# A change to a kernel

A Trainium2 kernel in Tile. Each change is traced through the code before it is run; then its result is given, and at the end why.

## The inputs

From the reference program:

~~~python
D_MODEL = 2048
BATCH = 1
SEQ = 512
DEPTH = 1
CHUNK = 64
D_MIX = D_MODEL
D_HGRN = D_MIX // 2
HGRN_HEAD_DIM = 128
HGRN_HEADS = D_HGRN // HGRN_HEAD_DIM
D_SSM = D_MIX - D_HGRN
SSM_HEAD_DIM = 64
SSM_HEADS = D_SSM // SSM_HEAD_DIM
SSM_GROUPS = 4
SSM_HPG = SSM_HEADS // SSM_GROUPS
SSM_STATE = 128
SSM_CONV = 4
SSM_CONV_DIM = D_SSM + 2 * SSM_GROUPS * SSM_STATE
D_IN_PROJ = 4 * D_HGRN + D_SSM + SSM_CONV_DIM + SSM_HEADS
D_FF = 5632
FFN_CONV = 3
N_MOD = 6
EPS = 1e-6
DT_MIN = 1e-3
DT_MAX = 1e-1
A_MIN = 1.0
A_MAX = 16.0
kernel_name = 'hybrid_hgrn2_ssd_convffn_adaln'
_first_inputs = setup_inputs
_narrow_inputs = setup_inputs
~~~

The reference program's inputs, by name, type and shape:

~~~text
x: float32 [1, 512, 2048]
c: float32 [1, 2048]
w_mod: float32 [1, 2048, 12288]
b_mod: float32 [1, 12288]
norm1_w: float32 [1, 2048]
w_in: float32 [1, 2048, 7184]
hgrn_lb: float32 [2, 1024]
hgrn_gnorm_w: float32 [1, 1024]
ssd_conv_w: float32 [1, 4, 2048]
ssd_conv_b: float32 [1, 2048]
ssd_dt_bias: float32 [1, 16]
ssd_a_log: float32 [1, 16]
ssd_d: float32 [1, 16]
ssd_norm_w: float32 [1, 1024]
w_out: float32 [1, 2048, 2048]
norm2_w: float32 [1, 2048]
ffn_w_up: float32 [1, 2048, 11264]
ffn_conv_w: float32 [1, 3, 11264]
ffn_conv_b: float32 [1, 11264]
ffn_w_down: float32 [1, 5632, 2048]
final_norm_w: float32 [2048]
~~~

## The kernel

This version passes the check below. Parts that the changes do not touch are left out, as marked.

~~~python
from contextlib import ExitStack
import concourse.bass as bass
from concourse import mybir
from concourse._compat import with_exitstack
from concourse.masks import make_identity
F32 = mybir.dt.float32
F32R = mybir.dt.float32r
I8 = mybir.dt.int8
AF = mybir.ActivationFunctionType
ALU = mybir.AluOpType
PSUM = bass.MemoryType.PSUM
P = 128
S = 512
NT = S // P
D = 2048
KT = D // P
DH = 1024
HEADS = 8
GROUPS = 4
HPG = 4
HD = 64
DFF = 5632
NF = DFF // P
EPS = 1e-6
C_Q, C_F, C_V, C_G, C_Z, C_X, C_B, C_C, C_DT = 0, 1024, 2048, 3072, 4096, 5120, 6144, 6656, 7168
SEGMENTS = ((0, 0, 2), (1, 0, 2), (2, 0, 4), (1, 2, 6), (0, 2, 8), (2, 4, 10), (1, 6, 12), (None, 0, 16),
            (2, 10, 16), (0, 8, 16), (1, 12, 16))
LEVELS = (1, 2, 4, 8, 16, 32, 64)
# ... lines 29 to 35 left out
):
# ... lines 37 to 40 left out
    cst = ctx.enter_context(tc.tile_pool(name="cst", bufs=1))
    big = ctx.enter_context(tc.tile_pool(name="big", bufs=15))
    wst = ctx.enter_context(tc.tile_pool(name="wst", bufs=5))
    modp = ctx.enter_context(tc.tile_pool(name="modp", bufs=2))
    tmp = ctx.enter_context(tc.tile_pool(name="tmp", bufs=9))
    sml = ctx.enter_context(tc.tile_pool(name="sml", bufs=3))
    psa = ctx.enter_context(tc.tile_pool(name="psa", bufs=6, space=PSUM))
    psm = ctx.enter_context(tc.tile_pool(name="psm", bufs=2, space=PSUM))
    uid = [0]
    def nm(s):
        uid[0] += 1
        return f"{s}_{uid[0]}"
    def E(dtype=F32, name="e", tag="e"):
        return big.tile([P, 2048], dtype, tag=tag, name=nm(name), bufs={"e": 13, "y": 2, "a": 2}[tag])
    def T(name="t", dtype=F32):
        return tmp.tile([P, 512], dtype, tag="t", name=nm(name))
    wide = [0]
    def ACC(name="acc"):
        if wide[0]:
            wide[0] += 1
            if wide[0] % 8 in (0, 1):
                return MIS(name)
        return psa.tile([P, 512], F32, tag="acc", name=nm(name))
    def MIS(name="mis"):
        return psm.tile([P, 512], F32, tag="mis", name=nm(name))
    def SM(cols, name="s"):
        return sml.tile([P, cols], F32, tag=f"s{cols}", name=nm(name))
    def CT(shape, name, dtype=F32):
        return cst.tile(shape, dtype, tag=name, name=name)
    V, A, G, PE = nc.vector, nc.scalar, nc.gpsimd, nc.tensor
    def bc(ap, shape):
        return ap.unsqueeze(len(ap.shape)).broadcast_to(shape)
    ident = CT([P, P], "ident")
    make_identity(nc, ident)
    ones = CT([P, P], "ones")
    V.memset(ones, 1.0)
    tri = CT([P, P], "tri")
    G.affine_select(out=tri, in_=ones, pattern=[[1, P]], base=0, channel_multiplier=-1,
                    compare_op=ALU.is_ge, fill=0.0)
    tri64 = CT([P, P], "tri64")
    V.tensor_copy(out=tri64, in_=tri)
    V.memset(tri64[0:64, 64:128], 0.0)
    suf = CT([P, P], "suf")
    G.affine_select(out=suf, in_=ones, pattern=[[-1, P]], base=-1, channel_multiplier=1,
                    compare_op=ALU.is_ge, fill=0.0)
    l1m = CT([P, P], "l1m")
    V.memset(l1m, 0.0)
    V.tensor_copy(out=l1m[0:64, 0:64], in_=suf[0:64, 0:64])
    V.tensor_scalar(out=l1m[64:128, 64:128], in0=tri[64:128, 64:128], scalar1=-1.0, scalar2=None, op0=ALU.mult)
    expo = CT([P, 32], "expo")
    V.memset(expo, -0.5)
    def vec_rows(parts, name, q=nc.gpsimd):
        rows = T(name + "r")
        r = 0
        for ap, k in parts:
            q.dma_start(out=rows[r:r + k, 0:P], in_=ap)
            r += k
        return rows, r, name
    def vec_t(rows, n, name):
        ps = MIS()
        PE.transpose(out=ps[:, 0:n], in_=rows[0:n, 0:P], identity=ident[0:n, 0:n])
        t = CT([P, n], name)
        V.tensor_copy(out=t, in_=ps[:, 0:n])
        return t
    def r1(ap):
        return ap.rearrange("o (r p) -> (o r) p", p=P)
    def r2(ap):
        return ap.rearrange("o w (r p) -> (o w r) p", p=P)
    rows_c = vec_rows([(r1(c), KT)], "cT", nc.sync)
    cT = vec_t(*rows_c)
    csig = SM(KT)
    A.activation(out=csig, in_=cT, func=AF.Sigmoid)
    V.tensor_tensor(out=cT, in0=cT, in1=csig, op=ALU.mult)
    def wchunk(dram, k0, nk, pieces):
        raw = wst.tile([P, 2, 512], F32, tag="raw", name=nm("raw"))
        hi = wst.tile([P, 2, 512], F32R, tag="hi", name=nm("whi"), bufs=2)
        lo = wst.tile([P, 2, 512], F32R, tag="lo", name=nm("wlo"), bufs=2)
        o = w = 0
        parts = []
        for c0, n in pieces:
# ... lines 121 to 123 left out
            if n < P:
                shp = [P, nk, HD // n, n]
                parts.append((hi[:, 0:nk, o:o + HD].rearrange("p k (r n) -> p k r n", n=n),
                              hi[:, 0:nk, o + HD:o + P].rearrange("p k (r n) -> p k r n", n=n),
                              raw[:, 0:nk, o:o + n].unsqueeze(2).broadcast_to(shp)))
            else:
                w = o + n
            o += n
        if w:
            parts.insert(0, (hi[:, 0:nk, 0:w], lo[:, 0:nk, 0:w], raw[:, 0:nk, 0:w]))
        with tc.high_priority(offset=600):
            for h_, l_, r_ in parts:
                A.copy(out=h_, in_=r_)
                V.tensor_tensor(out=l_, in0=r_, in1=h_.bitcast(F32), op=ALU.subtract)
        return hi, lo
    def mm3(ps, lh, ll, rh, rl, first, last):
        PE.matmul(out=ps, lhsT=lh, rhs=rh, start=first, stop=False)
        PE.matmul(out=ps, lhsT=lh, rhs=rl, start=False, stop=False)
        PE.matmul(out=ps, lhsT=ll, rhs=rh, start=False, stop=last)
    modT = CT([P, 80], "modT")
    MCOL = {0: 0, 1: 16, 3: 32, 4: 48, 2: 64}
    def mod_unit(part, j4):
        acc = modp.tile([P, 512], F32, tag="macc", name=nm("macc"))
        c0 = part * D + j4 * 512
        last = None
        for q in range(9):
            if q < 8:
                m = wst.tile([P, 2, 512], F32, tag="raw", name=nm("m"))
                nc.sync.dma_start(out=m, in_=wmod[q * 256:(q + 1) * 256, c0:c0 + 512].rearrange(
                    "(k p) n -> p k n", p=P))
            for k in range(2 if q else 0):
                kt = 2 * q - 2 + k
                if kt == 0:
                    V.tensor_scalar(out=acc, in0=last[:, k, :], scalar1=cT[:, kt:kt + 1], scalar2=None, op0=ALU.mult)
                else:
                    V.scalar_tensor_tensor(out=acc, in0=last[:, k, :], scalar=cT[:, kt:kt + 1], in1=acc,
                                           op0=ALU.mult, op1=ALU.add)
            last = m
            if q < 8:
                yield
        ps = MIS()
        if part == 5:
            PE.matmul(out=ps, lhsT=ones, rhs=acc, start=True, stop=True)
            g = gates[part][:, j4 * 512:(j4 + 1) * 512]
            V.tensor_tensor(out=g, in0=g, in1=ps, op=ALU.add)
        else:
            for i in range(4):
                PE.matmul(out=ps[:, i:i + 1], lhsT=acc[:, i * P:(i + 1) * P], rhs=ones[:, 0:1], start=True, stop=True)
            k = 4 * j4
            o = MCOL[part] + k
            V.tensor_tensor(out=modT[:, o:o + 4], in0=ps[:, 0:4], in1=bT[:, part * 16 + k:part * 16 + k + 4],
                            op=ALU.add)
            if part == 4:
                V.scalar_tensor_tensor(out=modT[:, o:o + 4], in0=modT[:, o:o + 4], scalar=1.0, in1=n2T[:, k:k + 4],
                                       op0=ALU.add, op1=ALU.mult)
        yield
    bg = []
    rate, credit = [0], [0]
    def tick(n=None):
        credit[0] += rate[0] if n is None else n
        while credit[0] >= 1:
            credit[0] -= 1
            while bg:
                if next(bg[0], "end") == "end":
                    bg.pop(0)
                else:
                    break
    def mod_pair(j2):
        acc = modp.tile([P, 512], F32, tag="macc", name=nm("macc"))
        for q in range(8):
            m = wst.tile([P, 2, 512], F32, tag="raw", name=nm("m"))
# ... lines 195 to 206 left out
        with tc.high_priority(offset=3000 if j2 else 0):
# ... lines 208 to 218 left out
    def gate_tile(part):
        g = E(name="gate", tag="a")
        nc.scalar.dma_start(out=g, in_=b_mod[0, part * D:(part + 1) * D].partition_broadcast(P))
        gates[part] = g
    def rstd_of(ssq, n, width):
        ms = SM(n, "ms")
        V.tensor_scalar(out=ms, in0=ssq, scalar1=1.0 / width, scalar2=EPS, op0=ALU.mult, op1=ALU.add)
        r = SM(n, "rstd")
        G.tensor_tensor(out=r, in0=ms, in1=expo[:, 0:n], op=ALU.pow)
        return r
    def rstd_bcast(rs):
        ps = MIS()
        for t in range(NT):
            PE.matmul(out=ps[:, t * P:(t + 1) * P], lhsT=rs[:, t:t + 1].broadcast_to([P, P]), rhs=ident,
                      start=True, stop=True)
        return ps
    def transposed_one(src, dst, k0, t, evac, ps, n=4):
        for j in range(n):
            PE.transpose(out=ps[:, j * P:(j + 1) * P], in_=src[:, (k0 + j) * P:(k0 + j + 1) * P], identity=ident)
        o = dst.rearrange("p (j s) -> p j s", j=4)[:, k0 % 4:k0 % 4 + n, t * P:(t + 1) * P]
        i = ps[:, 0:n * P].rearrange("p (j s) -> p j s", j=n)
        if evac % 2:
            A.copy(out=o, in_=i)
        else:
            V.tensor_copy(out=o, in_=i)
    def modulate(src, kt, rb, a, sh, hi, lo):
        t = T("hm")
        V.scalar_tensor_tensor(out=t, in0=src, scalar=a, in1=rb, op0=ALU.mult, op1=ALU.mult)
        A.activation(out=hi, in_=t, func=AF.Identity, bias=sh)
        V.scalar_tensor_tensor(out=lo, in0=t, scalar=sh, in1=hi.bitcast(F32), op0=ALU.add, op1=ALU.subtract)
    xs_ = [E(name="x") for _ in range(NT)]
    xT = [E(name="xT", tag="a" if q == 3 else "e") for q in range(4)]
    def x_load(t):
        nc.sync.dma_start(out=xs_[t], in_=xd[t * P:(t + 1) * P, :])
    xr = {}
    def x_rstd(t):
        ssq = SM(1, "ssq")
        A.activation(out=xbc[t].rearrange("p b s -> p (b s)"), in_=xs_[t], func=AF.Square, accum_out=ssq)
        ms = SM(1, "ms")
        xr[t] = r = SM(1, "rstd")
        A.activation(out=ms, in_=ssq, func=AF.Copy, scale=1.0 / D, bias=EPS)
        G.tensor_tensor(out=r, in0=ms, in1=expo[:, 0:1], op=ALU.pow)
    def x_norm(t):
        A.activation(out=xs_[t], in_=xs_[t], func=AF.Copy, scale=xr[t])
        for q in range(4):
            transposed_one(xs_[t], xT[q], 4 * q, t, q < 3, ACC())
# ... lines 265 to 267 left out
    def h_slot(kt):
        q, j = divmod(kt, 4)
        if j == 0:
            htiles[q] = (E(F32R, "hhi"), E(F32R, "hlo"))
        hi, lo = htiles[q]
        hhi[kt], hlo[kt] = hi[:, j * 512:(j + 1) * 512], lo[:, j * 512:(j + 1) * 512]
    def make_h1(kt):
        h_slot(kt)
        src = xT[kt // 4][:, (kt % 4) * 512:(kt % 4 + 1) * 512]
        t = T("hm")
        A.activation(out=t, in_=src, func=AF.Identity, scale=modT[:, 16 + kt:17 + kt], bias=modT[:, kt:kt + 1])
        A.copy(out=hhi[kt], in_=t)
        V.tensor_tensor(out=hlo[kt], in0=t, in1=hhi[kt].bitcast(F32), op=ALU.subtract)
    def make_h2(kt, src, rb):
        h_slot(kt)
        modulate(src, kt, rb, modT[:, 48 + kt:49 + kt], modT[:, 32 + kt:33 + kt], hhi[kt], hlo[kt])
    ytile = []
    def yv(t):
        return ytile[t // 2].rearrange("p (t f) -> p t f", t=2)[:, t % 2, :]
    xbc = {}
    def ssd_block(ps, g, which):
        ch = {0: 2 * g, 1: 2 * g + 1, 2: 8 + g, 3: 12 + g}[which]
        y = T("cy")
        A.activation(out=y, in_=ps, func=AF.Identity, scale=cwT[:, 48 + ch:49 + ch], bias=cbT[:, ch:ch + 1])
        for k in (1, 2, 3):
            V.scalar_tensor_tensor(out=y[:, k:], in0=ps[:, :S - k], scalar=cwT[:, (3 - k) * 16 + ch:(3 - k) * 16 + ch + 1],
                                   in1=y[:, k:], op0=ALU.mult, op1=ALU.add)
        A.activation(out=xbc[g][:, which, :], in_=y, func=AF.Silu)
    drm = ctx.enter_context(tc.tile_pool(name="drm", bufs=1, space=bass.MemoryType.DRAM))
    acrow = drm.tile([64, P], F32, tag="acrow", name="acrow")
# ... lines 298 to 300 left out
    e3 = CT([P, 3, 64], "e3")
    def ssd_dt(src):
        pt = MIS()
        for t in range(NT):
            PE.transpose(out=pt[:, t * P:(t + 1) * P], in_=src[:, t * P:(t + 1) * P], identity=ident)
        xb, e, z, z2, p = (T(s_)[:, 0:64] for s_ in ("xb", "en", "zz", "z2", "pp"))
        def c4(t_):
            return t_.rearrange("p (c h) -> p c h", c=4)
        V.tensor_tensor(out=c4(xb), in0=c4(pt)[:, :, 0:16], in1=dtb.unsqueeze(1).broadcast_to([P, 4, 16]), op=ALU.add)
        V.tensor_tensor(out=c4(xb), in0=c4(pt)[:, :, 64:80], in1=c4(xb), op=ALU.add)
        V.scalar_tensor_tensor(out=e, in0=xb, scalar=-1.0, in1=xb, op0=ALU.mult, op1=ALU.min)
        A.activation(out=e, in_=e, func=AF.Exp)
        V.tensor_scalar(out=z, in0=e, scalar1=2.0, scalar2=None, op0=ALU.add)
        V.reciprocal(out=z, in_=z)
        V.tensor_tensor(out=z, in0=z, in1=e, op=ALU.mult)
        V.tensor_tensor(out=z2, in0=z, in1=z, op=ALU.mult)
        V.tensor_scalar(out=p, in0=z2, scalar1=1.0 / 19, scalar2=None, op0=ALU.mult)
        for k in (17, 15, 13, 11, 9, 7, 5, 3):
            V.scalar_tensor_tensor(out=p, in0=p, scalar=1.0 / k, in1=z2, op0=ALU.add, op1=ALU.mult)
        V.scalar_tensor_tensor(out=p, in0=p, scalar=1.0, in1=z, op0=ALU.add, op1=ALU.mult)
        V.tensor_scalar(out=xb, in0=xb, scalar1=0.0, scalar2=None, op0=ALU.max)
        V.scalar_tensor_tensor(out=dtt, in0=p, scalar=2.0, in1=xb, op0=ALU.mult, op1=ALU.add)
        V.tensor_tensor(out=c4(dta), in0=c4(dtt), in1=an.unsqueeze(1).broadcast_to([P, 4, 16]), op=ALU.mult)
        pc = MIS()
        for i, m in enumerate((tri, suf, ones, tri64, l1m)):
            PE.matmul(out=pc[:, i * 64:(i + 1) * 64], lhsT=m, rhs=dta, start=True, stop=True)
        A.activation(out=e3.rearrange("p a b -> p (a b)"), in_=pc[:, 0:192], func=AF.Exp)
        V.tensor_scalar(out=negb[:, :, :, 0].rearrange("p h c -> p c h"),
                        in0=pc[:, 192:256].rearrange("p (c h) -> p c h", h=16),
                        scalar1=-1.0, scalar2=None, op0=ALU.mult)
        V.tensor_copy(out=negb[:, :, :, 1].rearrange("p h c -> p c h"),
                      in_=pc[:, 256:320].rearrange("p (c h) -> p c h", h=16))
        pr = MIS()
        PE.matmul(out=pr[0:64, 0:P], lhsT=dta, rhs=tri64, start=True, stop=True)
        ar = T("acr")
        V.tensor_copy(out=ar[0:64, 0:P], in_=pr[0:64, 0:P])
        nc.gpsimd.dma_start(out=acrow, in_=ar[0:64, 0:P])
    def ssd_mix(g):
# ... lines 339 to 342 left out
        dt3 = dtt.rearrange("p (c h) -> p c h", h=16)
        hs = slice(4 * g, 4 * g + 4)
        if not ytile:
            ytile.extend([E(name="y", tag="y"), E(name="y", tag="y")])
# ... lines 347 to 349 left out
        def ycols(cp):
            return ytile[cp].rearrange("p (t f) -> p t f", t=2)[:, :, g * 256:(g + 1) * 256]
        def h4(ap):
            return ap.rearrange("p c (h f) -> p c h f", h=4)
        ps = MIS()
        for t in range(NT):
            PE.matmul(out=ps[:, t * P:(t + 1) * P], lhsT=xb[:, 2, t * P:(t + 1) * P],
                      rhs=xb[:, 3, t * P:(t + 1) * P], start=True, stop=True)
            yield 0
        cbm = T("cbm")
        V.tensor_tensor(out=cbm.rearrange("p (c t) -> p c t", c=4), in0=ps.rearrange("p (c t) -> p c t", c=4),
                        in1=tri.unsqueeze(1).broadcast_to([P, 4, P]), op=ALU.mult)
        mt = {}
        def decay(h):
            hh = 4 * g + h
            m = mt[h] = T("mm")
            nc.gpsimd.dma_start(out=m.rearrange("p (c t) -> p c t", c=4),
                                in_=acrow.rearrange("(c h) t -> h c t", h=16)[hh].partition_broadcast(P))
            m8 = m.rearrange("p (a t) -> p a t", a=8)
            V.tensor_tensor(out=m8, in0=m8, in1=bc(negb[:, hh, :, :].rearrange("p c b -> p (c b)"), [P, 8, 64]),
                            op=ALU.add)
            V.tensor_scalar(out=m, in0=m, scalar1=0.0, scalar2=None, op0=ALU.min)
            A.activation(out=m, in_=m, func=AF.Exp)
            V.tensor_tensor(out=m, in0=m, in1=cbm, op=ALU.mult)
        decay(0)
        for cp in range(2):
            ps = MIS()
            for cc in range(2):
                for b in range(2):
                    t = 2 * cp + cc
                    PE.transpose(out=ps[:, cc * 256 + b * P:cc * 256 + (b + 1) * P], in_=xb[:, b, t * P:(t + 1) * P],
                                 identity=ident)
                    yield 0
            xv = ps.rearrange("p (c h f) -> p c h f", c=2, h=4)
            shp = [P, 2, 4, HD]
            c2 = slice(2 * cp, 2 * cp + 2)
            V.tensor_tensor(out=h4(xdt[:, c2, :]), in0=xv, in1=bc(dt3[:, c2, hs], shp), op=ALU.mult)
            V.tensor_tensor(out=h4(ycols(cp)), in0=xv,
                            in1=bc(dskip[:, hs].unsqueeze(1).broadcast_to([P, 2, 4]), shp), op=ALU.mult)
            V.tensor_tensor(out=h4(xdec[:, c2, :]), in0=h4(xdt[:, c2, :]), in1=bc(dec[:, c2, hs], shp), op=ALU.mult)
        bt = xb[:, 2, :].rearrange("p (c n) -> p c n", c=4)
        ps = MIS()
        for t in range(NT):
            PE.transpose(out=ps[:, t * P:(t + 1) * P], in_=xb[:, 2, t * P:(t + 1) * P], identity=ident)
            yield 0
        A.copy(out=bt, in_=ps.rearrange("p (c f) -> p c f", c=4))
        yield 3
        hst = []
        pst = None
        for cch in range(3):
            if cch % 2 == 0:
                pst = MIS()
            pc = pst[:, (cch % 2) * 256:(cch % 2 + 1) * 256]
            PE.matmul(out=pc, lhsT=bt[:, cch, :], rhs=xdec[:, cch, :], start=True, stop=True)
            yield 0
            hn = xb[:, cch // 2, (cch % 2) * 256:(cch % 2 + 1) * 256]
            if cch == 0:
                V.tensor_copy(out=hn, in_=pc)
            else:
                V.tensor_tensor(out=hn.rearrange("p (h f) -> p h f", h=4), in0=hst[-1].rearrange("p (h f) -> p h f", h=4),
                                in1=bc(cdb[:, cch, hs], [P, 4, HD]), op=ALU.mult)
                V.tensor_tensor(out=hn, in0=hn, in1=pc, op=ALU.add)
            hst.append(hn)
        for h in range(4):
            if h < 3:
                decay(h + 1)
            ps = MIS()
            for cch in range(4):
                PE.matmul(out=ps[:, cch * HD:(cch + 1) * HD], lhsT=mt[h][:, cch * P:(cch + 1) * P],
                          rhs=xdt[:, cch, h * HD:(h + 1) * HD], start=True, stop=True)
                yield 0
            for cp in range(2):
                yh = ycols(cp)[:, :, h * HD:(h + 1) * HD]
                V.tensor_tensor(out=yh, in0=yh, in1=ps[:, cp * 128:(cp + 1) * 128].rearrange("p (t f) -> p t f", t=2),
                                op=ALU.add)
            if h < 3:
                ps = MIS()
                cch = h + 1
                PE.matmul(out=ps[:, 0:256], lhsT=xb[:, 3, cch * P:(cch + 1) * P], rhs=hst[h], start=True, stop=True)
                t = T("yo")[:, 0:256]
                V.tensor_tensor(out=t.rearrange("p (h f) -> p h f", h=4),
                                in0=ps[:, 0:256].rearrange("p (h f) -> p h f", h=4),
                                in1=bc(eac[:, cch, hs], [P, 4, HD]), op=ALU.mult)
                yo = yv(cch)[:, g * 256:(g + 1) * 256]
                V.tensor_tensor(out=yo, in0=yo, in1=t, op=ALU.add)
                yield 0
    otile = []
    vtiles = {}
    orstd = CT([P, 8, 4], "orstd")
    def ov(t):
        return otile[t // 2].rearrange("p (t f) -> p t f", t=2)[:, t % 2, :]
    def hgrn_f(ps, h, f, k):
        A.activation(out=f, in_=ps, func=AF.Sigmoid)
        V.tensor_scalar(out=f, in0=f, scalar1=omlT[:, h:h + 1], scalar2=lbT[:, h:h + 1], op0=ALU.mult, op1=ALU.add)
        A.activation(out=k, in_=ps, func=AF.Sigmoid, scale=-1.0)
        V.tensor_scalar(out=k, in0=k, scalar1=omlT[:, h:h + 1], scalar2=None, op0=ALU.mult)
    def hgrn_q(ps):
        q = T("q")
        A.activation(out=q, in_=ps, func=AF.Sigmoid)
        V.tensor_tensor(out=q, in0=q, in1=ps, op=ALU.mult)
        return q
    def hgrn_mix(h, f, k, q):
        vt = vtiles[h // 4].rearrange("p (c n) -> p c n", c=4)[:, :, (h % 4) * P:(h % 4 + 1) * P]
        ps = MIS()
        for cch in range(4):
            sl = slice(cch * P, (cch + 1) * P)
            PE.matmul(out=ps[:, sl], lhsT=k[:, sl], rhs=q[:, sl], start=True, stop=True)
            yield 0
        att = T("att")
        V.tensor_tensor(out=att.rearrange("p (c t) -> p c t", c=4), in0=ps.rearrange("p (c t) -> p c t", c=4),
                        in1=ident.unsqueeze(1).broadcast_to([P, 4, P]), op=ALU.mult)
        V.tensor_tensor(out=q, in0=q, in1=f, op=ALU.mult)
        yield 2
        tcur = f
        for lv in LEVELS:
            nb = S // (2 * lv)
            ps = MIS()
            npc = P // (2 * lv)
            qv = q.rearrange("p (b two j) -> p b two j", two=2, j=lv)
            kv = k.rearrange("p (b two j) -> p b two j", two=2, j=lv)
            for cch in range(4):
                PE.matmul(out=ps[:, cch * 64:(cch + 1) * 64], lhsT=k[:, cch * P:(cch + 1) * P],
                          rhs=qv[:, cch * npc:(cch + 1) * npc, 1, :], start=True, stop=True)
                if cch < 3:
                    yield 0
            tv = tcur.rearrange("p (b two) -> p b two", two=2)
            V.tensor_tensor(out=qv[:, :, 1, :], in0=qv[:, :, 1, :], in1=bc(tv[:, :, 0], [P, nb, lv]), op=ALU.mult)
            V.tensor_tensor(out=kv[:, :, 0, :], in0=kv[:, :, 0, :], in1=bc(tv[:, :, 1], [P, nb, lv]), op=ALU.mult)
            av = att.rearrange("p (b two j) -> p b two j", two=2, j=lv)[:, :, 1, :]
            V.copy_predicated(out=av, mask=lmask[lv].rearrange("p (b j) -> p b j", j=lv),
                              data=ps[:, 0:256].rearrange("p (b j) -> p b j", j=lv))
            V.tensor_tensor(out=tv[:, :, 0], in0=tv[:, :, 0], in1=tv[:, :, 1], op=ALU.mult)
            tcur = tv[:, :, 0]
            yield 2
        kt_ = T("Kt")[:, 0:3 * P]
        ps = MIS()
        for cch in range(3):
            PE.transpose(out=ps[:, cch * P:(cch + 1) * P], in_=k[:, cch * P:(cch + 1) * P], identity=ident)
            yield 0
        A.copy(out=kt_, in_=ps[:, 0:3 * P])
        yield 1
        ps = MIS()
        for cch in range(3):
            sl = slice(cch * P, (cch + 1) * P)
            PE.matmul(out=ps[:, sl], lhsT=kt_[:, sl], rhs=vt[:, cch, :], start=True, stop=True)
            yield 0
        st = T("st")
        V.tensor_copy(out=st[:, 0:P], in_=ps[:, 0:P])
        for cch in (1, 2):
            V.scalar_tensor_tensor(out=st[:, cch * P:(cch + 1) * P], in0=st[:, (cch - 1) * P:cch * P],
                                   scalar=tcur[:, cch:cch + 1], in1=ps[:, cch * P:(cch + 1) * P],
                                   op0=ALU.mult, op1=ALU.add)
        po = MIS()
        for cch in range(4):
            sl = slice(cch * P, (cch + 1) * P)
            PE.matmul(out=po[:, sl], lhsT=att[:, sl], rhs=vt[:, cch, :], start=True, stop=(cch == 0))
            yield 0
            if cch > 0:
                PE.matmul(out=po[:, sl], lhsT=q[:, sl], rhs=st[:, (cch - 1) * P:cch * P], start=False, stop=True)
                yield 0
        if not otile:
            otile.extend([E(name="o"), E(name="o")])
        for cp in range(2):
            A.copy(out=otile[cp].rearrange("p (t f) -> p t f", t=2)[:, :, h * P:(h + 1) * P],
                   in_=po[:, cp * 256:(cp + 1) * 256].rearrange("p (t f) -> p t f", t=2))
        sq = SM(4, "osq")
        for cch in range(4):
            junk = SM(P, "junk")
            A.activation(out=junk, in_=ov(cch)[:, h * P:(h + 1) * P], func=AF.Square, accum_out=sq[:, cch:cch + 1])
        r = rstd_of(sq, 4, P)
        V.tensor_copy(out=orstd[:, h, :], in_=r)
    active, waiting = [], []
    def small(n=1):
        for g_ in active:
            g_[1] -= 1
        for _ in range(n):
            while len(active) < 2 and waiting:
                active.append([waiting.pop(0), 0])
            for g_ in active:
                if g_[1] <= 0:
                    active.remove(g_)
                    w = next(g_[0], None)
                    if w is not None:
                        g_[1] = w
                        active.append(g_)
                    break
    def drain():
        while active or waiting:
            small()
    def feat_group(pieces, blocks, chunk_src=win, kts=range(0, KT, 2), accs=None, span=(0, KT),
                   rhs=None, kk_in=False):
        accs = accs or [ACC() for _ in blocks]
        rh, rl = rhs or (hhi, hlo)
        for k0 in kts:
            hi, lo = wchunk(chunk_src, k0, 2, pieces)
            tick()
            nb = len(blocks)
            for it in range(2 * nb):
                kk, b = (it % 2, it // 2) if kk_in else divmod(it, nb)
                kt = k0 + kk
                a_, b_ = accs[b], blocks[b]
                lh, ll = hi[:, kk, b_], lo[:, kk, b_]
                if pieces[0][1] < P:
                    PE.matmul(out=a_, lhsT=lh, rhs=rh[kt], start=kt == span[0], stop=False)
                    PE.matmul(out=a_, lhsT=lh, rhs=rl[kt], start=False, stop=kt == span[1] - 1)
                else:
                    mm3(a_, lh, ll, rh[kt], rl[kt], kt == span[0], kt == span[1] - 1)
                small()
        return accs
    def tok_group(dram, c0, lhi, llo, order, w=512, before=None, kk_in=False):
        accs = [ACC()[:, 0:w] for _ in range(NT)]
        n = len(order)
        for i in range(0, n, 2):
            if before:
                before(order[i])
            hi, lo = wchunk(dram, order[i], 2, [(c0, w)])
            tick()
            for it in range(2 * NT):
                kk, t = (it % 2, it // 2) if kk_in else divmod(it, NT)
                kt = order[i] + kk
                ts = slice(t * P, (t + 1) * P)
                mm3(accs[t], lhi[kt][:, ts], llo[kt][:, ts], hi[:, kk, 0:w], lo[:, kk, 0:w],
                    i + kk == 0, i + kk == n - 1)
                small()
        return accs
    def bl(i):
        return slice(i * P, (i + 1) * P)
    lmask = {}
    def level_masks():
        one8 = tmp.tile([P, 256], I8, tag="t", name="one8")
        V.memset(one8, 1)
        for h in LEVELS:
            nb = P // (2 * h)
            m = CT([P, 256], f"lm{h}", I8)
            G.affine_select(out=m, in_=one8, pattern=[[0, 4], [-2 * h, nb], [0, h]], base=0,
                            channel_multiplier=1, compare_op=ALU.is_ge, fill=0.0)
            G.affine_select(out=m, in_=m, pattern=[[0, 4], [2 * h, nb], [0, h]], base=h - 1,
                            channel_multiplier=-1, compare_op=ALU.is_ge, fill=0.0)
            lmask[h] = m
    sets = {
        0: [([(C_X, 256), (C_B, P), (C_C, P)], [(0, 0), (0, 1), (0, 2), (0, 3)]),
            ([(C_X + 256, 256)], [(1, 0), (1, 1)])],
        1: [([(C_X + 512, 256), (C_B + 2 * P, P), (C_C + 2 * P, P)], [(2, 0), (2, 1), (2, 2), (2, 3)]),
            ([(C_B + P, P), (C_C + P, P)], [(1, 2), (1, 3)])],
        2: [([(C_X + 768, 256), (C_B + 3 * P, P), (C_C + 3 * P, P)], [(3, 0), (3, 1), (3, 2), (3, 3)]),
            ([(C_DT, 16)], [None])],
    }
    for g in range(4):
        xbc[g] = E(name="xbc").rearrange("p (b s) -> p b s", b=4)
    dtraw = T("dtraw")
    steps = [(p, q) for p in range(8) for q in range(9)]
    gens = [mod_pair(p) for p in range(8)]
    def advance(p, q=8):
        while steps and steps[0] <= (p, q):
            next(gens[steps.pop(0)[0]], None)
    for t in range(NT):
        x_load(t)
    rows_1 = vec_rows([(r1(b_mod), 96), (r1(norm1_w), 16), (r1(norm2_w), 16)], "p1", nc.sync)
    for t in range(NT):
        x_rstd(t)
        x_norm(t)
        advance(0, 2 * t + 1)
    p1 = vec_t(*rows_1)
    bT, n1T, n2T = p1[:, 0:96], p1[:, 96:112], p1[:, 112:128]
    advance(0, 8)
    rows_2 = vec_rows([(r1(hgrn_gnorm_w), 8), (r1(ssd_norm_w), 8), (r2(ssd_conv_w), 64), (r1(ssd_conv_b), 16),
                       (hgrn_lb.rearrange("l (r p) -> (l r) p", p=P), 16)], "p2")
    level_masks()
    seen = set()
    n_piece = 0
    def v_group(grp):
        accs = tok_group(win, C_V + 512 * grp, hhi, hlo, list(range(KT)), before=lambda kt: advance(*divmod(9 + 2 * kt + 45, 9)) if not grp else None)
        vt = E(name="v")
        vtiles[grp] = vt
        for t in range(NT):
            A.copy(out=vt[:, t * 512:(t + 1) * 512], in_=accs[t])
    for st, k0, k1 in SEGMENTS:
        if k0 == 2 and st == 1:
            p2 = vec_t(*rows_2)
            gnT, snT, cwT, cbT = p2[:, 0:8], p2[:, 8:16], p2[:, 16:80], p2[:, 80:96]
            lb0, lb1 = p2[:, 96:104], p2[:, 104:112]
            lmx = SM(8)
            V.tensor_tensor(out=lmx, in0=lb0, in1=lb1, op=ALU.max)
            lbT, omlT = CT([P, 8], "lbT"), CT([P, 8], "omlT")
            le0, le1 = SM(8), SM(8)
            V.tensor_tensor(out=le0, in0=lb0, in1=lmx, op=ALU.subtract)
            V.tensor_tensor(out=le1, in0=lb1, in1=lmx, op=ALU.subtract)
            A.activation(out=le0, in_=le0, func=AF.Exp)
            A.activation(out=le1, in_=le1, func=AF.Exp)
            V.tensor_tensor(out=le1, in0=le1, in1=le0, op=ALU.add)
            V.reciprocal(out=le1, in_=le1)
            V.tensor_tensor(out=lbT, in0=le0, in1=le1, op=ALU.mult)
            V.tensor_scalar(out=omlT, in0=lbT, scalar1=-1.0, scalar2=1.0, op0=ALU.mult, op1=ALU.add)
            rows_h = T("ph")[:, 0:48]
            for i, ap in enumerate((ssd_dt_bias, ssd_a_log, ssd_d)):
                nc.gpsimd.dma_start(out=rows_h[:, 16 * i:16 * i + 16], in_=ap[0].partition_broadcast(P))
            dtb, an, dskip = (CT([P, 16], s_) for s_ in ("dtb", "an", "dskip"))
            V.tensor_copy(out=dtb, in_=rows_h[:, 0:16])
            V.tensor_copy(out=dskip, in_=rows_h[:, 32:48])
            A.activation(out=an, in_=rows_h[:, 16:32], func=AF.Exp)
            V.tensor_scalar(out=an, in0=an, scalar1=-1.0, scalar2=None, op0=ALU.mult)
        if st is None:
            v_group(0)
            continue
        accs = [[ACC() for _ in b] for _, b in sets[st]]
        for ka in range(k0, k1, 2):
            advance(ka // 2)
            for (pieces, blocks), ac in zip(sets[st], accs):
                feat_group(pieces, [bl(i) for i in range(len(blocks))], kts=[ka], accs=ac, span=(k0, k1))
            n_piece += 1
            tgt = n_piece * 7 // 2
            advance(*divmod(9 + tgt, 9))
        for (_, blocks), ac in zip(sets[st], accs):
            for b_, a_ in zip(blocks, ac):
                src, d_ = (a_, dtraw) if b_ is None else (a_, xbc[b_[0]][:, b_[1], :])
                if st not in seen:
                    A.copy(out=d_, in_=src)
                else:
                    V.tensor_tensor(out=d_, in0=d_, in1=src, op=ALU.add)
                if k1 == KT and b_ is not None:
                    ssd_block(d_, *b_)
        if k1 == KT and st == 2:
            ssd_dt(dtraw)
        seen.add(st)
    for g in (0, 3, 2, 1):
        waiting.append(ssd_mix(g))
    v_group(1)
    bg.extend(mod_unit(4, j) for j in range(4))
    for pr in range(4):
        h0 = 2 * pr
        rate[0] = 0.5
        accs = feat_group([(C_F + P * h0, 256), (C_Q + P * h0, 256)], [bl(i) for i in range(4)])
        fkt = E(name="FK", tag="a").rearrange("p (a s) -> p a s", a=4)
        for i in range(2):
            f_, k_ = fkt[:, 2 * i, :], fkt[:, 2 * i + 1, :]
            hgrn_f(accs[i], h0 + i, f_, k_)
            waiting.append(hgrn_mix(h0 + i, f_, k_, hgrn_q(accs[2 + i])))
    bg.extend([mod_unit(2, j) for j in range(4)] + [mod_unit(3, j) for j in range(4)])
    rate[0] = 1.5
    for j in range(2):
        accs = tok_group(win, C_Z + 512 * j, hhi, hlo, list(range(KT)))
        ysq = SM(8, "ysq")
        for t in range(NT):
            sg = T("zs")
            A.activation(out=sg, in_=accs[t], func=AF.Silu)
            yo = yv(t)[:, j * 512:(j + 1) * 512]
            V.tensor_tensor(out=yo, in0=yo, in1=sg, op=ALU.mult)
            for i in range(2):
                A.activation(out=sg[:, 0:256], in_=yo[:, i * 256:(i + 1) * 256], func=AF.Square,
                             accum_out=ysq[:, 2 * t + i:2 * t + i + 1])
        r = rstd_of(ysq, 8, 256)
        for t in range(NT):
            yo = yv(t)[:, j * 512:(j + 1) * 512]
            for i in range(2):
# ... lines 704 to 707 left out
    def make_mix(kt):
        q, j = divmod(kt, 4)
        if q not in mt_:
            mt_[q] = (E(F32R, "mhi"), E(F32R, "mlo"))
        hi, lo = mt_[q][0][:, j * 512:(j + 1) * 512], mt_[q][1][:, j * 512:(j + 1) * 512]
        mhi[kt], mlo[kt] = hi, lo
        src, col, w = (ov, kt, gnT[:, kt:kt + 1]) if kt < 8 else (yv, kt - 8, snT[:, kt - 8:kt - 7])
        ps = MIS()
        for t in range(NT):
            PE.transpose(out=ps[:, t * P:(t + 1) * P], in_=src(t)[:, col * P:(col + 1) * P], identity=ident)
        A.activation(out=hi, in_=ps, func=AF.Copy, scale=w)
        V.scalar_tensor_tensor(out=lo, in0=ps, scalar=w, in1=hi.bitcast(F32), op0=ALU.mult, op1=ALU.subtract)
    for j in range(2):
        accs = tok_group(win, C_G + 512 * j, hhi, hlo, list(range(KT)))
        if j:
            drain()
        for kt in range(8 + 4 * j, 12 + 4 * j):
            make_mix(kt)
        for t in range(NT):
            sg = T("gs")
            A.activation(out=sg, in_=accs[t], func=AF.Silu)
            for i in range(4):
                h = 4 * j + i
                o = ov(t)[:, h * P:(h + 1) * P]
                V.scalar_tensor_tensor(out=o, in0=o, scalar=orstd[:, h, t:t + 1], in1=sg[:, i * P:(i + 1) * P],
                                       op0=ALU.mult, op1=ALU.mult)
    order = list(range(8, 16)) + list(range(0, 8))
    for kt in range(8):
        make_mix(kt)
    x1 = []
    for t in range(NT):
        x1t = E(name="x1")
        nc.sync.dma_start(out=x1t, in_=xd[t * P:(t + 1) * P, :])
        x1.append(x1t)
    x1T = []
    for q in range(4):
        x1T.append(E(name="x1T", tag=("y", "y", "a", "e")[q]))
    ssq2 = E(name="ssq2", tag="a")[:, 0:512]
    def x1f(kt):
        return x1T[kt // 4][:, (kt % 4) * 512:(kt % 4 + 1) * 512]
    def turn_x(kt):
        ps = MIS()
        for t in range(NT):
            PE.transpose(out=ps[:, t * P:(t + 1) * P], in_=x1[t][:, kt * P:(kt + 1) * P], identity=ident)
            yield 0
        A.copy(out=x1f(kt), in_=ps)
    def turn_x1(q, t, bank):
        ps = bank()
        for j in range(4):
            PE.transpose(out=ps[:, j * P:(j + 1) * P], in_=x1f(4 * q + j)[:, t * P:(t + 1) * P], identity=ident)
            yield 0
        A.copy(out=x1[t][:, q * 512:(q + 1) * 512], in_=ps)
    waiting.extend(turn_x(kt) for kt in range(KT))
    for n in range(4):
        accs = feat_group([(512 * n, 512)], [bl(i) for i in range(4)], chunk_src=wout, kts=order[::2], span=(8, 8),
                          rhs=(mhi, mlo), kk_in=True)
        with tc.high_priority(offset=2000 if n == 3 else 0):
            for i in range(4):
                kt = 4 * n + i
                V.scalar_tensor_tensor(out=x1f(kt), in0=accs[i], scalar=modT[:, 64 + kt:65 + kt], in1=x1f(kt),
                                       op0=ALU.mult, op1=ALU.add)
                if kt == 0:
                    A.activation(out=ssq2, in_=x1f(kt), func=AF.Square)
                else:
                    sq = T("sq")
                    A.activation(out=sq, in_=x1f(kt), func=AF.Square)
                    V.tensor_tensor(out=ssq2, in0=ssq2, in1=sq, op=ALU.add)
        if n == 0:
            waiting.extend(turn_x1(0, t, MIS) for t in range(NT))
        if n == 2:
            drain()
    tick(99)
    with tc.high_priority(offset=2000):
        ps = MIS()
        for t in range(NT):
            PE.matmul(out=ps[:, t:t + 1], lhsT=ssq2[:, t * P:(t + 1) * P], rhs=ones[:, 0:1], start=True, stop=True)
        ssqs = SM(4, "ssq")
        V.tensor_copy(out=ssqs, in_=ps[:, 0:4])
        rb = rstd_bcast(rstd_of(ssqs, 4, D))
    for q in range(1, 4):
        for t in range(NT):
            for _ in turn_x1(q, t, ACC):
                pass
    for kt in range(KT):
        make_h2(kt, x1T[kt // 4][:, (kt % 4) * 512:(kt % 4 + 1) * 512], rb)
    fcw = CT([P, 3 * 2 * NF], "fcw")
    fcb = CT([P, 2 * NF], "fcb")
    fw = r2(ffn_conv_w)
    for i in range(3):
        rows = T("fr")
        nc.scalar.dma_start(out=rows[0:2 * NF, 0:P], in_=fw[i * 2 * NF:(i + 1) * 2 * NF, :])
        ps = MIS()
        PE.transpose(out=ps[:, 0:2 * NF], in_=rows[0:2 * NF, 0:P], identity=ident[0:2 * NF, 0:2 * NF])
        V.tensor_copy(out=fcw[:, i * 2 * NF:(i + 1) * 2 * NF], in_=ps[:, 0:2 * NF])
    rows = T("fr")
    nc.scalar.dma_start(out=rows[0:2 * NF, 0:P], in_=r1(ffn_conv_b))
    ps = MIS()
    PE.transpose(out=ps[:, 0:2 * NF], in_=rows[0:2 * NF, 0:P], identity=ident[0:2 * NF, 0:2 * NF])
    V.tensor_copy(out=fcb, in_=ps[:, 0:2 * NF])
# ... lines 807 to 811 left out
    def conv3(ps, ch):
        y = T("fy")
        A.activation(out=y, in_=ps, func=AF.Identity, scale=fcw[:, 4 * NF + ch:4 * NF + ch + 1], bias=fcb[:, ch:ch + 1])
        V.scalar_tensor_tensor(out=y[:, 1:], in0=ps[:, :S - 1], scalar=fcw[:, 2 * NF + ch:2 * NF + ch + 1], in1=y[:, 1:],
                               op0=ALU.mult, op1=ALU.add)
        V.scalar_tensor_tensor(out=y[:, 2:], in0=ps[:, :S - 2], scalar=fcw[:, ch:ch + 1], in1=y[:, 2:],
                               op0=ALU.mult, op1=ALU.add)
        return y
    def up(u):
        f0 = 2 * u
        accs = feat_group([(f0 * P, 256), (DFF + f0 * P, 256)], [bl(0), bl(2), bl(1), bl(3)], chunk_src=wup, kk_in=True)
# ... lines 823 to 832 left out
    def down(p):
        for q in range(4):
            accs = tok_group(wdn, q * 512, ahi, alo, list(range(4 * p, 4 * p + 4)), kk_in=True)
            cs = slice(q * 512, (q + 1) * 512)
            for t in range(NT):
                m = T("g2")
                V.tensor_tensor(out=m, in0=accs[t], in1=gates[5][:, cs], op=ALU.mult)
                V.tensor_tensor(out=x1[t][:, cs], in0=x1[t][:, cs], in1=m, op=ALU.add)
    def down_last(p):
        whi, wlo = [], []
        for q in range(4):
            whi.append(E(F32R, "dhi").rearrange("p (k n) -> p k n", k=4))
            wlo.append(E(F32R, "dlo").rearrange("p (k n) -> p k n", k=4))
            for h in range(2):
                raw = wst.tile([P, 2, 512], F32, tag="raw", name=nm("raw"))
# ... lines 848 to 884 left out
    NP = NF // 4
# ... lines 886 to 896 left out
_INS = ['x', 'c', 'w_mod', 'b_mod', 'norm1_w', 'w_in', 'hgrn_lb', 'hgrn_gnorm_w', 'ssd_conv_w', 'ssd_conv_b',
        'ssd_dt_bias', 'ssd_a_log', 'ssd_d', 'ssd_norm_w', 'w_out', 'norm2_w', 'ffn_w_up', 'ffn_conv_w',
        'ffn_conv_b', 'ffn_w_down', 'final_norm_w']
_OUTS = [((1, 512, 2048), 'float32')]
def kernel(**inputs):
# ... lines 902 to 907 left out
    for name in _INS:
        a = _np.ascontiguousarray(inputs[name])
        arrays[f"in_{name}_dram"] = a
        args.append(nc.dram_tensor(f"in_{name}_dram", a.shape, mybir.dt.from_np(a.dtype), kind="ExternalInput").ap())
    for i, (shape, dtype) in enumerate(_OUTS):
        import numpy as np
        args.append(nc.dram_tensor(f"out_{i}_dram", shape, mybir.dt.from_np(np.dtype(dtype)), kind="ExternalOutput").ap())
# ... lines 915 to 919 left out
~~~

## The check

Each version is built for the chip and then run in the instruction-level simulator with its race detector on. The run must end, and the outputs must be finite and agree with the reference within bounds. A version can fail by a data race, a semaphore race, a deadlock, NaN or inf, wrong values, a read of memory that it has not written, or a refusal by the build. The simulator fills memory that was never written with NaN and refuses most reads of bytes that still belong to an earlier tile. Tile gives a tile its slot at its first write; tiles of one tag take their slots in the order in which the code first writes them, while other ready work may be reordered; a deadlock over slots is found when the kernel is built. The race detector takes semaphore waits and drains, with what follows from them, as order. Queue order serves between TensorE's matmuls and transposes, except in the row-tile case below; on another engine it does not order a compute instruction's write after an earlier compute instruction's read, whatever the distance. It also counts as data races, when nothing orders them, two engines on one PSUM bank and 32-partition quadrant, reads included; two matmuls from different row tiles of one tiling mode into one bank and quadrant; and two Pool instructions in which different Q7 cores both read or both write the same 16 partitions, the cores being counted from each operand's start partition. A wait on an engine's compute instruction covers its earlier compute instructions. Most reads of SBUF or PSUM bytes last written under another tensor's name are refused, padding included.

## Change 1, to the kernel above

~~~diff
--- before.py
+++ after.py
@@ -72,6 +72,8 @@
         return ap.unsqueeze(len(ap.shape)).broadcast_to(shape)
     ident = CT([P, P], "ident")
     make_identity(nc, ident)
+    flip = CT([P, P], "flip")
+    V.tensor_copy(out=flip, in_=ident[:, ::-1])
     ones = CT([P, P], "ones")
     V.memset(ones, 1.0)
     tri = CT([P, P], "tri")
@@ -438,15 +440,31 @@
     orstd = CT([P, 8, 4], "orstd")
     def ov(t):
         return otile[t // 2].rearrange("p (t f) -> p t f", t=2)[:, t % 2, :]
+    def slot(cch):
+        return slice((cch % 2 * 2 + cch // 2) * P, (cch % 2 * 2 + cch // 2 + 1) * P)
+    def in_slots(dst, src):
+        d = dst.rearrange("p (e c s) -> p e c s", e=2, c=2)
+        i = src.rearrange("p (c e s) -> p c e s", e=2, c=2)
+        return ((d[:, 0, :, :], i[:, :, 0, :]), (d[:, 1, :, ::-1], i[:, :, 1, :]))
+    def halves(t, lv, second, inner=None, base=0, pairs=2):
+        a = t[:, 0:S]
+        es = S // 2 - lv if second else S // 2 + lv
+        inner = [1, lv] if inner is None else inner
+        dims = [list(a.ap[0]), [es, 2], [2 * lv, pairs * P // (2 * lv)]] + [inner]
+        return bass.AP(tensor=a.tensor, offset=a.offset + base + (lv if second else 0), ap=dims)
     def hgrn_f(ps, h, f, k):
-        A.activation(out=f, in_=ps, func=AF.Sigmoid)
+        for o, i in in_slots(f, ps):
+            A.activation(out=o, in_=i, func=AF.Sigmoid)
         V.tensor_scalar(out=f, in0=f, scalar1=omlT[:, h:h + 1], scalar2=lbT[:, h:h + 1], op0=ALU.mult, op1=ALU.add)
-        A.activation(out=k, in_=ps, func=AF.Sigmoid, scale=-1.0)
+        for o, i in in_slots(k, ps):
+            A.activation(out=o, in_=i, func=AF.Sigmoid, scale=-1.0)
         V.tensor_scalar(out=k, in0=k, scalar1=omlT[:, h:h + 1], scalar2=None, op0=ALU.mult)
     def hgrn_q(ps):
         q = T("q")
-        A.activation(out=q, in_=ps, func=AF.Sigmoid)
-        V.tensor_tensor(out=q, in0=q, in1=ps, op=ALU.mult)
+        for o, i in in_slots(q, ps):
+            A.activation(out=o, in_=i, func=AF.Sigmoid)
+        for o, i in in_slots(q, ps):
+            V.tensor_tensor(out=o, in0=o, in1=i, op=ALU.mult)
         return q
     def hgrn_mix(h, f, k, q):
         vt = vtiles[h // 4].rearrange("p (c n) -> p c n", c=4)[:, :, (h % 4) * P:(h % 4 + 1) * P]
@@ -460,31 +478,28 @@
                         in1=ident.unsqueeze(1).broadcast_to([P, 4, P]), op=ALU.mult)
         V.tensor_tensor(out=q, in0=q, in1=f, op=ALU.mult)
         yield 2
-        tcur = f
         for lv in LEVELS:
-            nb = S // (2 * lv)
+            kk = T("kk")[:, 0:256]
+            A.copy(out=kk.rearrange("p (b e j) -> p e b j", e=2, j=lv), in_=halves(k, lv, False))
             ps = MIS()
-            npc = P // (2 * lv)
-            qv = q.rearrange("p (b two j) -> p b two j", two=2, j=lv)
-            kv = k.rearrange("p (b two j) -> p b two j", two=2, j=lv)
-            for cch in range(4):
-                PE.matmul(out=ps[:, cch * 64:(cch + 1) * 64], lhsT=k[:, cch * P:(cch + 1) * P],
-                          rhs=qv[:, cch * npc:(cch + 1) * npc, 1, :], start=True, stop=True)
-                if cch < 3:
+            for pr in range(2):
+                o = ps[:, 0:256].rearrange("p (e c b j) -> p e c b j", e=2, c=2, j=lv)[:, :, pr, :, :]
+                PE.matmul(out=o, lhsT=kk[:, pr * P:(pr + 1) * P], rhs=halves(q, lv, True, base=pr * P, pairs=1),
+                          start=True, stop=True)
+                if pr == 0:
                     yield 0
-            tv = tcur.rearrange("p (b two) -> p b two", two=2)
-            V.tensor_tensor(out=qv[:, :, 1, :], in0=qv[:, :, 1, :], in1=bc(tv[:, :, 0], [P, nb, lv]), op=ALU.mult)
-            V.tensor_tensor(out=kv[:, :, 0, :], in0=kv[:, :, 0, :], in1=bc(tv[:, :, 1], [P, nb, lv]), op=ALU.mult)
-            av = att.rearrange("p (b two j) -> p b two j", two=2, j=lv)[:, :, 1, :]
-            V.copy_predicated(out=av, mask=lmask[lv].rearrange("p (b j) -> p b j", j=lv),
-                              data=ps[:, 0:256].rearrange("p (b j) -> p b j", j=lv))
-            V.tensor_tensor(out=tv[:, :, 0], in0=tv[:, :, 0], in1=tv[:, :, 1], op=ALU.mult)
-            tcur = tv[:, :, 0]
-            yield 2
+            q2, k1 = halves(q, lv, True), halves(k, lv, False)
+            V.tensor_tensor(out=k1, in0=k1, in1=halves(f, lv, True, inner=[0, lv]), op=ALU.mult)
+            V.tensor_tensor(out=q2, in0=q2, in1=halves(f, lv, False, inner=[0, lv]), op=ALU.mult)
+            V.copy_predicated(out=halves(att, lv, True), mask=lmask[lv].rearrange("p (e b j) -> p e b j", e=2, j=lv),
+                              data=ps[:, 0:256].rearrange("p (e b j) -> p e b j", e=2, j=lv))
+            fb = f.rearrange("p (e b two j) -> p e b two j", e=2, two=2, j=lv)
+            V.tensor_tensor(out=fb[:, :, :, 0, 0], in0=fb[:, :, :, 0, 0], in1=fb[:, :, :, 1, 0], op=ALU.mult)
+            yield 3
         kt_ = T("Kt")[:, 0:3 * P]
         ps = MIS()
         for cch in range(3):
-            PE.transpose(out=ps[:, cch * P:(cch + 1) * P], in_=k[:, cch * P:(cch + 1) * P], identity=ident)
+            PE.transpose(out=ps[:, cch * P:(cch + 1) * P], in_=k[:, slot(cch)], identity=ident)
             yield 0
         A.copy(out=kt_, in_=ps[:, 0:3 * P])
         yield 1
@@ -497,15 +512,22 @@
         V.tensor_copy(out=st[:, 0:P], in_=ps[:, 0:P])
         for cch in (1, 2):
             V.scalar_tensor_tensor(out=st[:, cch * P:(cch + 1) * P], in0=st[:, (cch - 1) * P:cch * P],
-                                   scalar=tcur[:, cch:cch + 1], in1=ps[:, cch * P:(cch + 1) * P],
+                                   scalar=f[:, slot(cch).start:slot(cch).start + 1], in1=ps[:, cch * P:(cch + 1) * P],
                                    op0=ALU.mult, op1=ALU.add)
+        fwd = T("fwd")
+        for n, o in enumerate((att, q)):
+            A.copy(out=fwd[:, n * 256:(n + 1) * 256].rearrange("p (c s) -> p c s", c=2),
+                   in_=o[:, 256:512].rearrange("p (c s) -> p c s", c=2)[:, :, ::-1])
+        def tokens(o, n, cch):
+            return fwd[:, n * 256 + cch // 2 * P:n * 256 + (cch // 2 + 1) * P] if cch % 2 else o[:, slot(cch)]
+        yield 1
         po = MIS()
         for cch in range(4):
             sl = slice(cch * P, (cch + 1) * P)
-            PE.matmul(out=po[:, sl], lhsT=att[:, sl], rhs=vt[:, cch, :], start=True, stop=(cch == 0))
+            PE.matmul(out=po[:, sl], lhsT=tokens(att, 0, cch), rhs=vt[:, cch, :], start=True, stop=(cch == 0))
             yield 0
             if cch > 0:
-                PE.matmul(out=po[:, sl], lhsT=q[:, sl], rhs=st[:, (cch - 1) * P:cch * P], start=False, stop=True)
+                PE.matmul(out=po[:, sl], lhsT=tokens(q, 1, cch), rhs=st[:, (cch - 1) * P:cch * P], start=False, stop=True)
                 yield 0
         if not otile:
             otile.extend([E(name="o"), E(name="o")])
@@ -518,6 +540,13 @@
             A.activation(out=junk, in_=ov(cch)[:, h * P:(h + 1) * P], func=AF.Square, accum_out=sq[:, cch:cch + 1])
         r = rstd_of(sq, 4, P)
         V.tensor_copy(out=orstd[:, h, :], in_=r)
+    def flip_v(grp):
+        for t in (1, 3):
+            v = vtiles[grp][:, t * 512:(t + 1) * 512]
+            ps = MIS()
+            PE.matmul(out=ps, lhsT=flip, rhs=v, start=True, stop=True)
+            A.copy(out=v, in_=ps)
+            yield 0
     active, waiting = [], []
     def small(n=1):
         for g_ in active:
@@ -581,10 +610,12 @@
         for h in LEVELS:
             nb = P // (2 * h)
             m = CT([P, 256], f"lm{h}", I8)
-            G.affine_select(out=m, in_=one8, pattern=[[0, 4], [-2 * h, nb], [0, h]], base=0,
-                            channel_multiplier=1, compare_op=ALU.is_ge, fill=0.0)
-            G.affine_select(out=m, in_=m, pattern=[[0, 4], [2 * h, nb], [0, h]], base=h - 1,
-                            channel_multiplier=-1, compare_op=ALU.is_ge, fill=0.0)
+            for e in range(2):
+                me = m[:, e * P:(e + 1) * P]
+                G.affine_select(out=me, in_=one8[:, 0:P], pattern=[[0, 2], [-2 * h, nb], [0, h]], base=-e * h,
+                                channel_multiplier=1, compare_op=ALU.is_ge, fill=0.0)
+                G.affine_select(out=me, in_=me, pattern=[[0, 2], [2 * h, nb], [0, h]], base=h - 1 + e * h,
+                                channel_multiplier=-1, compare_op=ALU.is_ge, fill=0.0)
             lmask[h] = m
     sets = {
         0: [([(C_X, 256), (C_B, P), (C_C, P)], [(0, 0), (0, 1), (0, 2), (0, 3)]),
@@ -679,6 +710,8 @@
         h0 = 2 * pr
         rate[0] = 0.5
         accs = feat_group([(C_F + P * h0, 256), (C_Q + P * h0, 256)], [bl(i) for i in range(4)])
+        if pr % 2 == 0:
+            waiting.append(flip_v(pr // 2))
         fkt = E(name="FK", tag="a").rearrange("p (a s) -> p a s", a=4)
         for i in range(2):
             f_, k_ = fkt[:, 2 * i, :], fkt[:, 2 * i + 1, :]
~~~

### Trace

1. Hunks in order.
 - `flip`: a new [128,128] F32 constant, 512 bytes per partition, written on VectorE from `ident[:, ::-1]`.
 - `slot`, `in_slots`, `halves`: index helpers. `hgrn_f` and `hgrn_q` write f, k, q through `in_slots`.
 - Level loop: a new T tile `kk`, two matmuls instead of four, hand-built APs on k, q, f, att, `yield 3`.
 - `kt_` and `st` use `slot(cch)`. New T tile `fwd`, `tokens`, and a `yield 1`.
 - `flip_v`: rewrites chunks 1 and 3 of a v tile through a MIS bank.
 - `level_masks`: each mask is built in two 128-column halves.
 - `flip_v` is queued at pr = 0 and 2.

2. `flip`. `make_identity(nc, ident)` stands before the copy, so the source is written. Row p of `flip` has its 1 at column 127-p. The matrix is symmetric, so `flip.T @ v` reverses the partitions. A step of -1 is a legal element step; the Trainium skill names step ±1 among VectorE's fast patterns.

3. Are f, k and q written in full? `in_slots` sees the source as (c e s), so chunk = 2c+e, and the destination as (e c s). Chunk 0 goes to slot 0, chunk 2 to slot 1, chunk 1 to slot 2, chunk 3 to slot 3. That agrees with `slot`: cch=1 gives 1*2+0=2, and cch=2 gives 0+1=1. The two halves cover 512 columns and odd chunks are reversed. Every column is written before the whole-tile `tensor_scalar`. In `hgrn_q` the multiply has o as in0 and out and i as the only PSUM input, with the same order on both sides.

4. Does `halves` pick the right positions? With second=False, e=0 starts at 0 and e=1 at 256+lv. With second=True, e=0 starts at lv and e=1 at lv+(256-lv)=256. A reversed chunk has its forward-first half in the physically later half, so both picks are right.
 - lv=1, second: starts 1 and 256, step 2, 128 blocks; last index 256+254=510.
 - lv=8, first: starts 0 and 264, step 16, 16 blocks; last index 264+240+7=511.
 - lv=64, second: starts 64 and 256, step 128, 2 blocks, run 64; last index 256+128+63=447.
 All stay within the 512-column row and dim 0 is the tensor's own partition dim, as the Trainium skill's SBUF page requires.

5. Level matmul. `kk` viewed (b e j) is filled through "p e b j", 2 × 128/lv × lv = 256 columns, all written. Slot pair pr owns 64/lv blocks, so `kk[:, pr*P:(pr+1)*P]` holds chunks 2pr and 2pr+1. Column b*2lv+e*lv+j equals the physical position of that key in its own slot: even chunks' first halves at e=0, odd chunks' physical second halves at e=1. Output partitions therefore match att's key rows.
 The rhs with base=pr*P, pairs=1 has shape [P,2,64/lv,lv]. The out view (e c b j)[:, :, pr] has the same shape, at columns e*128+pr*64. For lv=64, b=1. The second `start=True` clears bits, not data, and nothing accumulates, so the first pair's columns survive. All 256 columns are written before they are read.

6. Do foreign rows reach att? Each PSUM column block mixes keys of both chunks. The masks decide. For e=0, `base=0` and `h-1` keep p in [2hb, 2hb+h-1]. For e=1, `base=-h` and `h-1+h` keep p in [2hb+h, 2hb+2h-1]. With h=1: even rows, then odd rows. With h=64: 0..63, then 64..127. Pattern size 2*nb*h = 128 equals `me`'s width. Mask, data and `halves(att, lv, True)` all run e, (c b), j. Only the right chunk's keys are copied. This one is closed by the two affine selects per half.

7. Updates. k's first half takes f's second-half product, read with inner step 0 at that half's first physical element: base lv for e=0, 256 for e=1. q takes the other. Then `fb[:, :, :, 0, 0]` gets the product at the start of each physical 2lv block, which is where the next level reads. After lv=64 the chunk product sits at the slot start, and `f[:, slot(cch).start:...]` reads there. The k and q writes follow the copy and matmuls in program order, and Tile emits the waits from tracked accesses. The APs carry `a.tensor` and `a.offset`, so they name the same tile. Three free dims already appear on VectorE in `h4`; the Trainium skill gives an operand a 4-D layout.

8. State and output. Chunk 1 is transposed with reversed key rows, so v must be reversed too. `flip_v` reverses t=1 and t=3, and `vt[:, cch, :]` reads exactly those chunks. `fwd` takes columns 256:512 (chunks 1 and 3), un-reverses them, att at 0:256 and q at 256:512. `tokens` reads n*256+cch//2*128, so chunk 3 of q reads 384:512. Queries come out forward while the keys stay reversed on both sides.

9. Can a mix read v unflipped? `waiting.append(flip_v(pr // 2))` precedes the two `hgrn_mix` appends, and `small` starts generators first in, first out. flip_v ends on its third turn with zero delays. hgrn_mix(0) first touches vt after 4 matmul yields, 14 level yields and the transposes. At pr=2, `vtiles[1]` is flipped; heads 0 to 3 use `vtiles[0]`. Both v tiles exist by then.

10. T slots (9). In the levels a mix holds q, att, kk; at the end q, att, st, fwd. Two active mixes and two waiting q's can demand 10. Is that a deadlock? Say the second `fwd` waits: the first mix has its `fwd`, and its po matmuls need only a MIS bank, whose earlier `ps` ends with the st writes. They complete and free four slots, and none of that needs another T tile. If st waits instead, `kt_` is released by matmuls already emitted. With `sg` from the z loop in the queue, the po matmuls are still ready work on another tag. A mix now takes about 34 steps against 47, so fewer q's wait than before. No cycle forms.

11. MIS slots (2). Each mix holds one bank at a time, and flip_v evacuates its bank before it yields. The level's bank ends at `copy_predicated`. No generator gains a second live bank.

12. Space. Printed pools in bytes: big 17*8192=139264, wst 36864, modp 4096, tmp 18432, sml about 2016, printed constants about 8832, together 209504. Some constants (dtt, dta, negb) are on left-out lines; at about 1024 bytes the total is near 210528, and `flip` makes it 211040, under about 208 KiB. The left-out lines keep this from being exact.

13. Pool and banks. Both affine selects span all 128 partitions from 0, so the same cores own the same partitions. The ACT and VectorE reads of PSUM are separate tracked instructions on one tile, which Tile serialises by bank.

14. Weighing. No fault was found. The riskiest new access is the level matmul that mixes two chunks' keys; it is closed by the masks with `base=-e * h` and `base=h - 1 + e * h`. Residual risk lies in T-slot pressure, the small space margin and the builder's acceptance of hand-built and reversed APs. The forecast is that the version passes.

Verdict before the run: it passes the check (chance of passing: 80 in 100).

### Result

The version passed the check. It also gave the right result on a Trainium2 chip.

## Why change 1 passed

A near version deadlocked:

~~~text
DeadlockException: Deadlock detected!
Tile v_484_2887 (needed by I-2898, InstTensorCopy from kernel.py::656) is waiting for a slot of tag 'e' of pool 'big' (bufs=13); all of that tag's slots are held by hhi_142_781, hhi_209_1163, hhi_281_1597, hhi_57_317, hlo_143_782, hlo_210_1164, hlo_282_1598, hlo_58_318, v_315_1844, xbc_12_127, xbc_13_128, xbc_14_129, xbc_15_130.
Tile mis_496_2936 (needed by I-2937, InstMatmult from kernel.py::430) is waiting for a slot of tag 'mis' of pool 'psm' (bufs=2); all of that tag's slots are held by mis_486_2890, mis_488_2895.
[cut]
~~~

From that version to this one:

~~~diff
--- before.py
+++ after.py
@@ -541,4 +541,11 @@
         r = rstd_of(sq, 4, P)
         V.tensor_copy(out=orstd[:, h, :], in_=r)
+    def flip_v(grp):
+        for t in (1, 3):
+            v = vtiles[grp][:, t * 512:(t + 1) * 512]
+            ps = MIS()
+            PE.matmul(out=ps, lhsT=flip, rhs=v, start=True, stop=True)
+            A.copy(out=v, in_=ps)
+            yield 0
     active, waiting = [], []
     def small(n=1):
@@ -646,13 +653,6 @@
         vt = E(name="v")
         vtiles[grp] = vt
-        for t in (1, 3, 0, 2):
-            if t % 2:
-                vr = T("vr")
-                A.copy(out=vr, in_=accs[t])
-                ps = MIS()
-                PE.matmul(out=ps, lhsT=flip, rhs=vr, start=True, stop=True)
-                A.copy(out=vt[:, t * 512:(t + 1) * 512], in_=ps)
-            else:
-                A.copy(out=vt[:, t * 512:(t + 1) * 512], in_=accs[t])
+        for t in range(NT):
+            A.copy(out=vt[:, t * 512:(t + 1) * 512], in_=accs[t])
     for st, k0, k1 in SEGMENTS:
         if k0 == 2 and st == 1:
@@ -711,4 +711,6 @@
         rate[0] = 0.5
         accs = feat_group([(C_F + P * h0, 256), (C_Q + P * h0, 256)], [bl(i) for i in range(4)])
+        if pr % 2 == 0:
+            waiting.append(flip_v(pr // 2))
         fkt = E(name="FK", tag="a").rearrange("p (a s) -> p a s", a=4)
         for i in range(2):
~~~

The riskiest place is where v is reversed, because that step takes a bank from `psm`, which has only two. `flip_v` holds: `v = vtiles[grp][:, t * 512:(t + 1) * 512]` is a tile that `v_group` has already written, so `A.copy(out=v, in_=ps)` needs no new slot and the bank frees at once.

The near version reversed inside `v_group`. Its `A.copy(out=vt[:, t * 512:(t + 1) * 512], in_=ps)` was among the first writes of `vt`. The message shows v_484_2887 waiting for tag `e`, whose 13 slots are 8 h tiles, one v and four xbc. Both `mis` banks are held by mis_486_2890 and mis_488_2895, by the name counter (v_484, then vr, mis_486, vr, mis_488) the two flips of `t in (1, 3)`. mis_496_2936, a `ssd_mix` bank (by the diff's line numbers, line 430 is its `rhs=hst[h]` matmul), waits for them. A mix must finish its reads of its xbc to free it, so v waits on the mix, the mix on a bank, and the banks on v.

Now `v_group` leaves only `accs` waiting on `vt`. While `wide[0]` is 0 these are `acc` tiles from `psa`, which the mixes do not use. The rule comes from the message and from slots being given at first write.

The trace in hindsight. The forecast was right. Steps 3 to 9 carry the arithmetic: slots, masks, reversed v. Step 11 came nearest to the real risk with "flip_v evacuates its bank before it yields", but did not ask whether the evacuation's destination already holds an `e` slot, which is the point the near version fails on.

Step 12 is false in "printed constants about 8832": the printed `CT` tiles sum to 8896, so the printed total is 209568 and, with its guessed 1024 bytes and `flip`, 211104, still under about 208 KiB. That step rests partly on left-out lines.

The step 10 counts of 34 and 47 yields recount correctly. The result settles the doubts over `t` slots, space and acceptance of the hand-built and reversed APs.

To carry over. When a step that takes a bank from a small PSUM tag is added, check whether its evacuation is the first write of a tile whose slot can be freed only by work needing that same tag. Writing back into a tile that already holds its slot avoids the cycle.
